# A change to a kernel

A Trainium2 kernel in raw Bass. Each change is traced through the code before it is run; then its result is given, and at the end why.

## The inputs

From the reference program:

~~~python
D_MODEL = 1024
BATCH = 1
SEQ = 256
DEPTH = 2
PLE_DIM = 256
NORM_EPS = 1e-6
MASK_VALUE = -1e30
SWA_Q_HEADS = 8
SWA_KV_HEADS = 2
SWA_HEAD_DIM = 64
SWA_WINDOW = 128
ROT_DIM = SWA_HEAD_DIM // 4
ROPE_THETA = 500000.0
GLA_HEADS = 4
GLA_DK = 64
GLA_DV = 128
GLA_GATE_RANK = 16
GLA_GATE_NORM = 16.0
GLA_CHUNK = 64
GDN_HEADS = 4
GDN_DK = 128
GDN_DV = 128
GDN_CONV = 4
GDN_CHUNK = 64
N_BRANCH = 3
N_GROUPS = 4
EXPERTS_PER_GROUP = 8
N_EXPERTS = N_GROUPS * EXPERTS_PER_GROUP
EXPERT_FF = 512
TOP_K = 2
MOE_BLOCK = 128
SWA_Q = SWA_Q_HEADS * SWA_HEAD_DIM
SWA_KV = SWA_KV_HEADS * SWA_HEAD_DIM
GLA_K = GLA_HEADS * GLA_DK
GLA_V = GLA_HEADS * GLA_DV
GDN_K = GDN_HEADS * GDN_DK
GDN_V = GDN_HEADS * GDN_DV
GDN_QKV = 2 * GDN_K + GDN_V
IN_SPLITS = (SWA_Q, SWA_KV, SWA_KV,
             GLA_K, GLA_K, GLA_V, GLA_GATE_RANK, GLA_V,
             GDN_QKV, GDN_HEADS, GDN_HEADS, GDN_V,
             N_BRANCH * D_MODEL)
IN_DIM = sum(IN_SPLITS)
~~~

The reference program's inputs, by name, type and shape:

~~~text
x: float32 [1, 256, 1024]
p: float32 [2, 1, 256, 256]
positions: int32 [1, 256]
attn_norm: float32 [2, 1024]
w_in: float32 [2, 1024, 7448]
q_norm: float32 [2, 64]
k_norm: float32 [2, 64]
sinks: float32 [2, 8]
gla_wa2: float32 [2, 16, 256]
gla_ba: float32 [2, 256]
gla_norm: float32 [2, 128]
gdn_conv: float32 [2, 4, 1536]
gdn_a_log: float32 [2, 4]
gdn_dt_bias: float32 [2, 4]
gdn_norm: float32 [2, 128]
w_br_a: float32 [2, 512, 1024]
w_br_b: float32 [2, 512, 1024]
w_br_c: float32 [2, 512, 1024]
w_o: float32 [2, 1024, 1024]
ffn_norm: float32 [2, 1024]
w_coarse: float32 [2, 1024, 4]
b_coarse: float32 [2, 4]
w_fine: float32 [2, 1024, 32]
b_fine: float32 [2, 32]
w_gate_e: float32 [2, 32, 1024, 512]
w_up_e: float32 [2, 32, 1024, 512]
w_down_e: float32 [2, 32, 512, 1024]
ple_norm: float32 [2, 1024]
w_ple_gate: float32 [2, 1024, 1024]
w_ple: float32 [2, 256, 1024]
~~~

## The kernel

This version passes the check below. Parts that the changes do not touch are left out, as marked.

~~~python
from contextlib import ExitStack
import numpy as np
import concourse.bass as bass
from concourse import mybir
F32 = mybir.dt.float32
I32 = mybir.dt.int32
ALU = mybir.AluOpType
ACT = mybir.ActivationFunctionType
AX = mybir.AxisListType
P = 128
D = 1024
SEQ = 256
T = SEQ // P
KT = D // P
EPS = 1e-6
BIG = 1e30
HEADS_A, KV_A, HD_A = 8, 2, 64
QK_A = (HEADS_A + KV_A) * HD_A
ROT = HD_A // 4
HALF = ROT // 2
H = 4
DK_B = 64
CHUNK = 64
RANK = 16
E = 32
GROUPS = 4
PER_GROUP = E // GROUPS
PAIRS = E // 2
FF = 512
FT = FF // P
CAP = 64
ROUNDS_MAX = 32
ROUNDS_LIMIT = PAIRS + 2 * SEQ // (CAP + 1)
PLE = 256
SLOT = 8 * 520
C_AQ, C_AK, C_BQ, C_BK, C_BV, C_LR, C_BR = 0, 512, 768, 1024, 1280, 1792, 1808
C_CQKV, C_BETA, C_CG, C_GATE = 2320, 3856, 3864, 4376
STATIC = [
# ... lines 39 to 48 left out
 J_GA0, J_WA, J_GA1, J_WO0, J_WO1, J_ROUTER, J_PG0, J_PG1, J_PLE) = range(24)
BEFORE_MOE = J_ROUTER + 1
NS = len(STATIC)
# ... lines 52 to 54 left out
LEVELS = 6
def _tables():
    t = {}
    t["ident"] = _s == _c
    t["causal"] = (_s <= _c) & _same
    t["after"] = (_s > _c) & _same
    t["chunk0"] = np.broadcast_to(_s < CHUNK, (P, P))
    t["chunk1"] = np.broadcast_to(_s >= CHUNK, (P, P))
    t["not_causal_big"] = np.where((_s <= _c) & _same, 0.0, BIG)
    for l in range(LEVELS):
        b = 1 << l
        t[f"level{l}"] = (_s // (2 * b) == _c // (2 * b)) & (_s // b % 2 == 0) & (_c // b % 2 == 1)
    t["ones"] = np.ones((P, P))
    t["before"] = _s < _c
    t["swa0"] = np.where(_c <= _s, 0.0, -BIG)
    k = np.arange(2 * P)[None, :]
    t["swa1"] = np.where((k > _s) & (k <= _s + P), 0.0, -BIG)
    t["pair_diag"] = (_s // DK_B) == (k // P)
    t["iota64"] = np.broadcast_to(np.arange(CAP), (P, CAP))
    t["iota32"] = np.broadcast_to(np.arange(ROUNDS_MAX), (P, ROUNDS_MAX))
    t["desc32"] = np.broadcast_to(E - np.arange(E), (P, E))
    t["desc4"] = np.broadcast_to(GROUPS - np.arange(GROUPS), (P, GROUPS))
    inv = (1.0 / (np.float32(500000.0) ** (np.arange(0, ROT, 2, dtype=np.float32) / np.float32(ROT))))
    t["inv_freq"] = np.broadcast_to(inv.astype(np.float32), (P, HALF))
    t["eps"] = np.full((P, 1), EPS)
    t["eps4"] = np.full((P, 1), 4 * EPS)
    t["one"] = np.ones((P, 1))
    at, off, parts = {}, 0, []
    for name, a in t.items():
        at[name] = (off, a.shape[1])
        off += a.shape[1]
        parts.append(np.asarray(a, np.float32))
    return at, np.concatenate(parts, 1)
TABLE_AT, TABLES = _tables()
ROWS = {"qk_gain": QK_A, "gla_norm": 128, "gdn_norm": 128, "sinks": HEADS_A, "dt_bias": H, "a_log": H,
        "b_router": 36}
ROW_AT, _o = {}, 0
for _n, _w in ROWS.items():
    ROW_AT[_n] = (_o, _w)
    _o += _w
ROW_N = _o
COLS = {"attn_norm": KT, "ffn_norm": KT, "ple_norm": KT, "conv": 48}
# ... lines 97 to 100 left out
COL_N = _o
class Signal:
    def __init__(self, sem, per):
        self.sem, self.per = sem, per
    def at(self, layer, k):
        return layer * self.per + k
def build(nc, a):
    with ExitStack() as ctx:
        _build(nc, a, ctx)
def _build(nc, a, ctx):
    L_N = a["x_layers"]
    def sb(name, shape, dt=F32):
        return ctx.enter_context(nc.sbuf_tensor(name, shape, dt))
    def signal(name, per=1):
        return Signal(ctx.enter_context(nc.semaphore(name)), per)
# ... lines 116 to 125 left out
    posi = sb("posi", [P, T], I32)
    small = sb("small", [P, 512])
    big_a = sb("big_a", [P, 14848])
    ps = ctx.enter_context(nc.psum_tensor("ps", [P, 8, 512], F32))
    class Arena:
        def __init__(self, ap):
            self.ap, self.off, self.size = ap, 0, ap.shape[1]
        def take(self, *dims, at=None):
            n = int(np.prod(dims))
            off = self.off if at is None else at
            if at is None:
                self.off += n
            assert off + n <= self.size, (off + n, self.size)
            v = self.ap[:, off:off + n]
            if len(dims) == 2:
                return v.rearrange("p (a b) -> p a b", a=dims[0])
            if len(dims) == 3:
                return v.rearrange("p (a b c) -> p a b c", a=dims[0], b=dims[1])
            return v
    A = Arena(big_a[:, :])
    scratch = Arena(ring[:, 3:6, :].rearrange("p s n -> p (s n)"))
    def table(name):
        o, n = TABLE_AT[name]
        return tab[:, o:o + n]
    def row(name):
        o, n = ROW_AT[name]
        return rows[:, o:o + n]
    def col(name):
        o, n = COL_AT[name]
        return cols[:, o:o + n]
    ident = table("ident")
    causal, after = table("causal"), table("after")
# ... lines 158 to 169 left out
    kg = scratch.take(T, 512)
    kd = scratch.take(T, 512)
    decT = scratch.take(T, 4, P)
    AT = scratch.take(T, 4, P)
    lower = scratch.take(T, 4, P)
    X = scratch.take(T, 4, P)
    XT = scratch.take(T, 4, P)
    Pm = scratch.take(T, 4, P)
    attG = scratch.take(T, 4, P)
    vnew = scratch.take(T, 512)
# ... lines 180 to 186 left out
    def in_h(i):
        return h_flat[:, 512 * i:512 * (i + 1)].rearrange("p (t n) -> p t n", t=T)
# ... lines 189 to 204 left out
    M = Arena(big_a[:, :])
# ... lines 206 to 237 left out
    def sm(*dims):
        n = int(np.prod(dims))
        v = small[:, so[0]:so[0] + n]
        so[0] += n
        assert so[0] <= 512
        if len(dims) == 2:
            return v.rearrange("p (a b) -> p a b", a=dims[0])
        if len(dims) == 3:
            return v.rearrange("p (a b c) -> p a b c", a=dims[0], b=dims[1])
        return v
# ... lines 248 to 252 left out
    beta = sm(T, H)
# ... lines 254 to 256 left out
    expG = sm(T, 4, H)
    negG = sm(T, H)
    betaG = sm(T, H)
# ... lines 260 to 263 left out
    den = sm(T, HEADS_A)
    esink = sm(T, HEADS_A)
    ra = [sm(T, 10, HALF) for _ in range(1)][0]
    so2 = sb("rope_tmp", [P, 3, T, 10, HALF])
    sso = sm(T, H)
    gmx = sm(T)
    m1 = sm(T)
# ... lines 271 to 275 left out
    pk = sm(T)
    s_tab = signal("tables_loaded")
    s_x0 = signal("x_loaded")
    s_par = signal("params_loaded", 3)
    s_par_used = signal("params_used")
    s_pin = signal("ple_input_loaded")
    s_slot = [signal(f"slot{i}_loaded") for i in range(6)]
    s_static_used = signal("static_chunk_used", NS)
# ... lines 284 to 309 left out
    s_trc_p = signal("c_transposed", 4)
    s_trc = signal("c_transposed_taken", 4)
    s_qd = signal("q_decayed")
# ... lines 313 to 322 left out
    s_wu_p = signal("w_u_products", T)
    s_wu = signal("w_u_ready", T)
    s_ws = signal("w_state", 3)
    s_vn = signal("v_new_ready", 4)
# ... lines 327 to 337 left out
    s_mg = signal("merge_added", 12)
# ... lines 339 to 363 left out
    s_mT = signal("merged_taken", 4)
# ... lines 365 to 395 left out
    def plan(eng, L, at, lo, hi):
        return eng.value_load(tbl[0:1, bass.ds(L * 64 + at, 1)], min_val=lo, max_val=hi)
    block = ctx.enter_context(nc.Block())
    def slot_view(j):
        name, c0, n = STATIC[j]
        kt = {"w_br_a": 4, "w_br_b": 4, "w_br_c": 4, "w_ple": 2}.get(name, KT)
        return ring[:, j % 3, 0:kt * n].rearrange("p (k n) -> p k n", k=kt)
    def chunk_used(L, j):
        return L * NS + 3 + j + 1
    def slot_loaded(L, j):
        return 16 * (L * (NS // 3 + PAIRS) + j // 3 + 1 + (PAIRS if j >= BEFORE_MOE else 0))
    def pair_loaded(L, c, pair):
        if c < 3:
            return 16 * (L * (NS // 3 + PAIRS) + BEFORE_MOE // 3 + pair + 1)
        return 16 * (L * PAIRS + pair + 1)
    @block.sync
    def _(sp):
        sp.dma_start(tab[:, :], a["tables"]).then_inc(s_tab.sem, 16)
        sp.dma_start(posi[:, :], a["positions"].rearrange("(t p) -> p t", p=P),
                     allow_slow_non_contiguous=True).then_inc(s_tab.sem, 16)
        sp.dma_start(x[:, :, :], a["x"].rearrange("(t p) d -> p t d", p=P)).then_inc(s_x0.sem, 16)
        moe = {"w_gate_e": a["w_gate_e"].rearrange("l e (p k) n -> (l e) p (k n)", k=KT),
               "w_up_e": a["w_up_e"].rearrange("l e (p k) n -> (l e) p (k n)", k=KT),
               "w_down_e": a["w_down_e"].rearrange("l e (p k) n -> (l e) p (k n)", k=FT)}
        def one(ap, i):
            return ap[bass.ds(i, 1)]
        with sp.Fori(0, L_N) as L:
            sp.wait_ge(s_par_used.sem, s_par_used.at(L, 1))
            sp.dma_start(cols[:, :], one(a["cols"], L).rearrange("l p n -> (l p) n")).then_inc(s_par.sem, 16)
            sp.dma_start(rows[:, :], one(a["rows"], L).rearrange("l n -> (l n)").partition_broadcast(P)
                         ).then_inc(s_par.sem, 16)
            sp.dma_start(wa2[:, :], one(a["wa2"], L).rearrange("l k n -> (l k) n")).then_inc(s_par.sem, 16)
            def load_static(j):
                name, c0, n = STATIC[j]
                kt = slot_view(j).shape[1]
                src = one(a[name], L)[:, :, c0:c0 + n].rearrange("l (p k) n -> (l p) k n", k=kt)
                sp.dma_start(slot_view(j), src).then_inc(s_slot[j % 3].sem, 16)
            for j in range(BEFORE_MOE):
                if j != J_AQ:
                    sp.wait_ge(s_static_used.sem, chunk_used(L, j - 2 if j == J_BK else j - 3))
                load_static(j)
            def load_pair(i, c):
                name = ("w_gate_e", "w_up_e", "w_down_e")[c // 2]
                src = one(moe[name], L * E + 2 * i + c % 2).rearrange("l p n -> (l p) n")
                sp.dma_start(ring[:, c, 0:4096], src).then_inc(s_slot[c].sem, 16)
            for c in range(3):
                sp.wait_ge(s_static_used.sem, chunk_used(L, BEFORE_MOE + c - 3))
                load_pair(0, c)
            sp.wait_ge(s_mT.sem, s_mT.at(L, 4))
            for c in range(3, 6):
                load_pair(0, c)
            sp.wait_ge(s_tbl.sem, L + 1)
            total = plan(sp, L, ROUNDS_MAX + PAIRS - 1, 1, 4096)
            with sp.Fori(1, PAIRS) as i:
                done = plan(sp, L, ROUNDS_MAX - 1 + i, 1, 4096)
                for s, c in ((s_gate, 0), (s_gate, 1), (s_up, 2), (s_up, 3), (s_down, 4), (s_down, 5)):
                    if c % 2 == 0:
                        sp.wait_ge(s.sem, done)
                    load_pair(i, c)
            sp.wait_ge(s_gate.sem, total)
            load_static(J_PG0)
            load_static(J_PG1)
            sp.wait_ge(s_up.sem, total)
            load_static(J_PLE)
        for t in range(T):
            sp.wait_ge(s_pg.sem, 4 * L_N + (3 if t == 0 else 4))
            sp.dma_start(a["out"].rearrange("(t p) d -> p t d", p=P)[:, t, :], x[:, t, :]).then_inc(s_out.sem, 16)
        sp.wait_ge(s_out.sem, 16 * T)
    @block.gpsimd
    def _(pool):
        pool.memset(blrT[:, :], 1.0).then_inc(s_zero.sem, 1)
        with pool.Fori(0, L_N) as L:
            for l in range(LEVELS):
                for t in range(T):
                    if l == 0:
                        pool.wait_ge(s_A.sem, s_A.at(L, t + 1))
                    else:
                        pool.wait_ge(s_P_p.sem, s_P_p.at(L, 2 * (l - 1) + t + 1))
                    pool.tensor_tensor(lower[:, t], AT[:, t],
                                       table(f"level{l}").unsqueeze(1).broadcast_to([P, 4, P]),
                                       ALU.mult).then_inc(s_lv.sem, 1)
            pool.wait_ge(s_wo.sem, s_wo.at(L, 1))
            pool.dma_start(pin, a["p"][bass.ds(L, 1)].rearrange("l (t p) n -> p (l t) n", p=P)
                           ).then_inc(s_pin.sem, 16)
            pool.memset(ye, 0.0)
            pool.memset(selwT, 0.0).then_inc(s_init.sem, 1)
    @block.tensor
    def _(pe):
        mm = nc.tensor.matmul
        tr = nc.tensor.transpose
        for c in range(3):
            pe.sem_inc(s_static_used.sem, 1)
        pe.sem_inc(s_swT_p.sem, 1)
        pe.wait_ge(s_tab.sem, 32)
        with pe.Fori(0, L_N) as L:
            def transpose_h(n):
                for t in range(T):
                    pe.wait_ge(s_h.sem, s_h.at(L, n * T + t + 1))
                    for q in range(2):
                        for k in range(4):
                            last = tr(ps[:, 4 + 2 * t + q, k * P:(k + 1) * P], h[:, t, 4 * q + k:D:KT], ident)
                        last.then_inc(s_hTp.sem, 1)
            def token_major(j, t, bank, c0, n, at=0):
                w = slot_view(j)
                for k in range(w.shape[1]):
                    last = mm(ps[:, bank, at:at + n], hT[:, k, t * P:(t + 1) * P], w[:, k, c0:c0 + n],
                              start=(k == 0), stop=(k == w.shape[1] - 1))
                return last
            def need(j):
                pe.wait_ge(s_slot[j % 3].sem, slot_loaded(L, j))
            transpose_h(0)
            pe.wait_ge(s_hT.sem, s_hT.at(L, 4))
            def channel_group(g):
                need(J_CQ + g)
                w = slot_view(J_CQ + g)
                if g == 2:
                    pe.wait_ge(s_conv_y.sem, s_conv_y.at(L, 1))
                for m in range(4):
                    b = (0 if g % 2 == 0 else 6) + m // 2
                    for k in range(KT):
                        last = mm(ps[:, b, (m % 2) * SEQ:(m % 2 + 1) * SEQ], w[:, k, m * P:(m + 1) * P],
                                  hT[:, k, :], start=(k == 0), stop=(k == KT - 1))
                last.then_inc(s_static_used.sem, 1)
            def conv_transposes(g):
                pe.wait_ge(s_conv_s.sem, s_conv_s.at(L, g + 1))
                if g:
                    pe.wait_ge(s_ct.sem, s_ct.at(L, g))
                for t in range(T):
                    for m in range(4):
                        last = tr(ps[:, 2 + t, m * P:(m + 1) * P], conv_y[:, m, t * P:(t + 1) * P], ident)
                last.then_inc(s_ct_p.sem, 1)
# ... lines 527 to 564 left out
            def c_transposes(i, src, b, ready):
                ready()
                for t in range(T):
                    for hh in range(H):
                        last = tr(ps[:, b + t, hh * P:(hh + 1) * P], src[:, t, hh * P:(hh + 1) * P], ident)
                last.then_inc(s_trc_p.sem, 1)
            def k_ready():
                pe.wait_ge(s_kqn.sem, L + 1)
                pe.wait_ge(s_pj_act.sem, s_pj_act.at(L, 1))
                pe.wait_ge(s_G.sem, s_G.at(L, 2))
# ... lines 575 to 580 left out
            def kb_ready():
                pe.wait_ge(s_kb.sem, L + 1)
                pe.wait_ge(s_pj_dve.sem, s_pj_dve.at(L, 2))
            c_transposes(1, tmpk, 4, kb_ready)
            def q_ready():
                pe.wait_ge(s_trc.sem, s_trc.at(L, 1))
# ... lines 587 to 600 left out
            def qd_ready():
                pe.wait_ge(s_qd.sem, L + 1)
            c_transposes(3, ct[:, :, 0:512], 6, qd_ready)
            units = [(J_BK, 0), (J_BK, 1), (J_AQ, 0), (J_AQ, 1)]
            def unit(i):
                j, t = units[i]
                if t == 0:
                    need(j)
                    pe.wait_ge(s_pj_act.sem, s_pj_act.at(L, 2 + i // 2))
                last = token_major(j, t, t, 0, 512)
                if t == 1:
                    last.then_inc(s_static_used.sem, 1)
# ... lines 613 to 644 left out
            for t in range(T):
# ... lines 646 to 649 left out
                for hh in range(H):
                    last = mm(ps[:, 4 + t, hh * P:(hh + 1) * P], XT[:, t, hh, :],
                              ct[:, t, 1024 + hh * P:1024 + (hh + 1) * P], start=True, stop=True)
                last.then_inc(s_wu_p.sem, 1)
            def scan(n):
                t, r = n // 2, CHUNK * (n % 2)
                if n:
                    pe.wait_ge(s_S.sem, s_S.at(L, n))
                    m = CHUNK if r == 0 else P
                    for hh in range(H):
                        last = mm(ps[0:m, 6, hh * P:(hh + 1) * P], wT[:, hh, t * P:t * P + m], Sc[:, hh, :],
                                  start=True, stop=True)
                    last.then_inc(s_ws.sem, 1)
                if n == 0:
                    pe.wait_ge(s_wu.sem, s_wu.at(L, 2))
                if n:
                    for hh in range(H):
                        mm(ps[r:r + CHUNK, 2 + t, hh * P:(hh + 1) * P], qdT_c[:, hh, t * P + r:t * P + r + CHUNK],
                           Sc[:, hh, :], start=(hh == 0), stop=(hh == H - 1), skip_group_check=True)
                pe.wait_ge(s_vn.sem, s_vn.at(L, n + 1))
                if n < 3:
                    for hh in range(H):
                        last = mm(ps[:, 7, hh * P:(hh + 1) * P], kd[r:r + CHUNK, t, hh * P:(hh + 1) * P],
                                  vnew[r:r + CHUNK, t, hh * P:(hh + 1) * P], start=True, stop=True)
                    last.then_inc(s_ds.sem, 1)
                if r:
                    for half in range(2):
                        o = CHUNK * half
                        for hh in range(H):
                            last = mm(ps[o:o + CHUNK, 2 + t, hh * P:(hh + 1) * P], attG[:, t, hh, o:o + CHUNK],
                                      vnew[:, t, hh * P:(hh + 1) * P],
                                      start=(t == 0 and half == 0 and hh == 0), stop=(hh == H - 1), skip_group_check=True)
                    last.then_inc(s_oc.sem, 1)
            def gla_state_product(n):
                t, r = n // 2, CHUNK * (n % 2)
                b = 1 - n % 2
                if n == 2:
                    pe.wait_ge(s_Sb.sem, s_Sb.at(L, 1))
                for g in range(2):
                    last = mm(ps[:, b, g * 256:(g + 1) * 256], kdb[r:r + CHUNK, t, g * P:(g + 1) * P],
                              bt[r:r + CHUNK, t, 512 + g * 256:512 + (g + 1) * 256], start=True, stop=True)
                last.then_inc(s_du_p.sem, 1)
            scan(0)
            pe.wait_ge(s_lar.sem, L + 1)
            for t in range(T):
                mm(ps[:, 0, t * 256:(t + 1) * 256], causal, la[:, t, :], start=True, stop=True)
            for t in range(T):
# ... lines 697 to 725 left out
            for t in range(T):
# ... lines 727 to 740 left out
                last.then_inc(s_oc.sem, 1)
            def y_transposes(n):
                pe.wait_ge(s_y.sem, s_y.at(L, n + 1))
                for t in range(T):
                    for k in range(4):
                        last = tr(ps[:, 6 + t, k * P:(k + 1) * P], y_of[n][:, t, k:512:4], ident)
                last.then_inc(s_yT_p.sem, 1)
            def merge_gates(n, jg):
                need(jg)
                for t in range(T):
                    if n:
                        pe.wait_ge(s_mg.sem, s_mg.at(L, 4 * n + t - 1))
                    last = token_major(jg, t, t, 0, 512)
                last.then_inc(s_static_used.sem, 1)
            def branch_product(t, f, jg):
                w = slot_view(jg + 1)
                for k in range(4):
                    last = mm(ps[:, 2 + t, :], yT[:, k, t * P:(t + 1) * P], w[:, k, f * 512:(f + 1) * 512],
                              start=(k == 0), stop=(k == 3))
                return last
            def merge_first(n, jg):
                need(jg + 1)
                pe.wait_ge(s_yT.sem, s_yT.at(L, n + 1))
                for t in range(T):
                    branch_product(t, 0, jg).then_inc(s_gt_p.sem, 1)
            def merge_second(n, jg):
                need(jg + 2)
                pe.wait_ge(s_mg.sem, s_mg.at(L, 4 * n + 1))
                token_major(jg + 2, 0, 0, 0, 512)
                branch_product(0, 1, jg).then_inc(s_gt_p.sem, 1)
                pe.wait_ge(s_mg.sem, s_mg.at(L, 4 * n + 2))
                branch_product(1, 1, jg).then_inc(s_static_used.sem, 1)
                token_major(jg + 2, 1, 1, 0, 512).then_inc(s_static_used.sem, 1)
            merge_gates(0, J_GC0)
            y_transposes(0)
            merge_first(0, J_GC0)
            merge_second(0, J_GC0)
# ... lines 778 to 782 left out
                tr(ps[:, 6, t * P:(t + 1) * P], aq[:, t, 512:640], ident)
                last = tr(ps[:, 6, 256 + t * P:256 + (t + 1) * P], kswap[:, t, :], ident)
            last.then_inc(s_tra_p.sem, 1)
            merge_gates(1, J_GB0)
            def score(hh, t, out):
                r = HD_A * (hh % 2)
                kv = hh // (HEADS_A // KV_A)
                keys = (kTa if kv == hh % 2 else kTb)[r:r + HD_A, 0:P * (t + 1)]
                return mm(out, qT_a[r:r + HD_A, hh // 2, t * P:(t + 1) * P], keys, start=True, stop=True)
            pe.wait_ge(s_tra.sem, L + 1)
            for hh in range(HEADS_A):
                last = score(hh, 0, ps[:, 4 + hh % 2, (hh // 2) * P:(hh // 2 + 1) * P])
            last.then_inc(s_sc_p.sem, 1)
            y_transposes(1)
            merge_first(1, J_GB0)
            pe.wait_ge(s_sc.sem, s_sc.at(L, 1))
            for hh in range(HEADS_A):
                b = (6, 4)[hh % 2] + hh // 4
                last = score(hh, 1, ps[:, b, (hh // 2 % 2) * SEQ:(hh // 2 % 2 + 1) * SEQ])
            last.then_inc(s_sc_p.sem, 1)
            merge_second(1, J_GB0)
            merge_gates(2, J_GA0)
            pe.wait_ge(s_pe.sem, L + 1)
            for i in range(6):
                if i >= 4:
# ... lines 808 to 818 left out
                                  start=(kb == 0), stop=(kb == t))
                last.then_inc(s_pv.sem, 1)
            y_transposes(2)
            merge_first(2, J_GA0)
            merge_second(2, J_GA0)
            pe.wait_ge(s_mg.sem, s_mg.at(L, 12))
            for t in range(T):
                for q in range(2):
                    for k in range(4):
                        last = tr(ps[:, 4 + 2 * t + q, k * P:(k + 1) * P], merged[:, t, 4 * q + k:D:KT], ident)
                    last.then_inc(s_mT_p.sem, 1)
            pe.wait_ge(s_mT.sem, s_mT.at(L, 4))
            for f in range(2):
                need(J_WO0 + f)
                for t in range(T):
                    token_major(J_WO0 + f, t, 2 * f + t, 0, 512).then_inc((s_wo, s_static_used)[t].sem, 1)
            transpose_h(1)
            pe.wait_ge(s_hT.sem, s_hT.at(L, 8))
            need(J_ROUTER)
            for t in range(T):
                last = token_major(J_ROUTER, t, 6, 0, 36, at=64 * t)
            last.then_inc(s_static_used.sem, 1)
            pe.wait_ge(s_init.sem, L + 1)
            for t in range(T):
# ... lines 843 to 849 left out
            mm(ps[:, 7, 2 * E:3 * E], table("ones"), chosen[:, 0, :], start=True, stop=False)
            mm(ps[:, 7, 2 * E:3 * E], table("ones"), chosen[:, 1, :], start=False, stop=True).then_inc(s_pos_p.sem, 1)
            def gather():
                for k in range(KT):
                    for t in range(T):
                        last = mm(ps[:, 4 + k // 4, (k % 4) * P:(k % 4 + 1) * P], h[:, t, k:D:KT],
                                  sel[:, t].rearrange("p j s -> p (j s)"), start=(t == 0), stop=(t == T - 1))
                last.then_inc(s_ga.sem, 1)
            def scatter():
                for t in range(T):
                    for f in range(2):
                        last = mm(ps[:, 2 * t + f, :], selwT[:, t * P:(t + 1) * P], ye[:, f * 512:(f + 1) * 512],
                                  start=False, stop=False, skip_group_check=True)
                return last
# ... lines 864 to 919 left out
            for f in range(2):
                need(J_PG0 + f)
                for t in range(T):
# ... lines 923 to 927 left out
                    if t == 1:
                        last.then_inc(s_static_used.sem, 1)
                    for k in range(2):
                        last = mm(ps[:, b + 1, :], pinT[:, k, t * P:(t + 1) * P], w[:, k, f * 512:(f + 1) * 512],
                                  start=(k == 0), stop=(k == 1))
                    last.then_inc((s_pg_p if i < 3 else s_static_used).sem, 1)
    @block.scalar
    def _(act):
        def fn(*args, **kw):
            return nc.scalar.activation(*args, **kw)
        eps, one = table("eps"), table("one")
        def table_of(function):
            fn(warm[:, 0:1], one, function)
        act.wait_ge(s_trig.sem, 1)
        fn(cossin[:, :, :, :], cossin[:, :, :, :], ACT.Sin).then_inc(s_trigd.sem, 1)
        act.sem_inc(s_swT.sem, 1)
        act.sem_inc(s_hg.sem, 1)
        act.sem_inc(s_ye.sem, 1)
        act.wait_ge(s_x0.sem, 16)
        with act.Fori(0, L_N) as L:
            def rms_of_x(n):
                for t in range(T):
                    if n == 0:
                        act.wait_ge(s_pg.sem, 4 * L + 3 + t)
                    else:
                        act.wait_ge(s_x.sem, s_x.at(L, (n - 1) * T + t + 1))
                    fn(h[:, t, :], x[:, t, :], ACT.Square, accum_out=ss[:, t:t + 1])
                    act.drain()
                    fn(rms[:, t:t + 1], ss[:, t:t + 1], ACT.Sqrt, scale=1.0 / D, bias=eps).then_inc(s_ss.sem, 1)
            rms_of_x(0)
            table_of(ACT.Tanh)
            act.wait_ge(s_par.sem, 48 * (L + 1))
            fn(nea, row("a_log"), ACT.Exp)
            for g in range(3):
                act.wait_ge(s_conv_y.sem, s_conv_y.at(L, g + 1))
                fn(conv_e, conv_y, ACT.Tanh, scale=0.5).then_inc(s_conv_e.sem, 1)
                if g == 2:
                    act.wait_ge(s_static_used.sem, chunk_used(L, J_CG))
                    fn(ba.rearrange("p t n -> p (t n)"), ps[:, 6, 0:16], ACT.Copy).then_inc(s_beta_e.sem, 1)
                    fn(cg, ps[:, 4:6, :], ACT.Tanh, scale=0.5).then_inc(s_gexp.sem, 1)
# ... lines 968 to 970 left out
                fn(ct[:, :, g * 512:(g + 1) * 512], ps[:, 2:4, :], ACT.Copy, scale=0.5
                   ).then_inc(s_ct.sem, 1)
            act.wait_ge(s_static_used.sem, chunk_used(L, J_BVT))
            act.wait_ge(s_zero.sem, 1)
            fn(blrT[0:RANK, :], ps[0:RANK, 7, 0:SEQ], ACT.Copy)
# ... lines 976 to 980 left out
            act.wait_ge(s_nsq.sem, L + 1)
            fn(ssq, ssq, ACT.Sqrt, bias=eps).then_inc(s_nr.sem, 1)
            act.wait_ge(s_G_p.sem, L + 1)
            fn(expG.rearrange("p t a h -> p (t a h)"), ps[:, 6, 64:96], ACT.Exp).then_inc(s_G.sem, 1)
            fn(negG, ps[:, 6, 64:96].rearrange("p (t a) -> p t a", t=T)[:, :, 0:4], ACT.Copy, scale=-1.0
               ).then_inc(s_G.sem, 1)
            act.wait_ge(s_static_used.sem, chunk_used(L, J_BR))
            fn(br, ps[:, 4:6, :], ACT.Tanh, scale=0.5).then_inc(s_gexp.sem, 1)
            def take_c(i, dst, b):
                act.wait_ge(s_trc_p.sem, s_trc_p.at(L, i + 1))
                for t in range(T):
                    last = fn(dst[:, :, t * P:(t + 1) * P], ps[:, b + t, :].rearrange("p (h n) -> p h n", h=H),
                              ACT.Copy)
                last.then_inc(s_trc.sem, 1)
            take_c(0, kT_c, 6)
            act.drain()
            for t in range(T):
                act.wait_ge(s_dm.sem, s_dm.at(L, t + 1))
                for hh in range(H):
                    last = fn(decT[:, t, hh, :], decT[:, t, hh, :], ACT.Exp, bias=negG[:, t, hh:hh + 1])
                last.then_inc(s_dec.sem, 1)
            act.wait_ge(s_static_used.sem, chunk_used(L, J_AKV))
            fn(aq[:, :, 512:768], ps[:, 0:2, 0:256], ACT.Copy)
            fn(bt[:, :, 0:256], ps[:, 0:2, 256:512], ACT.Copy).then_inc(s_pj_act.sem, 1)
# ... lines 1005 to 1007 left out
            for l in range(LEVELS):
# ... lines 1009 to 1013 left out
                if l in (1, 3):
                    act.wait_ge(s_static_used.sem, chunk_used(L, J_BK + l // 2))
                    if l == 1:
                        last = fn(bt[:, :, 256:768], ps[:, 0:2, :], ACT.Copy)
# ... lines 1018 to 1024 left out
            for t in range(T):
                act.wait_ge(s_wu_p.sem, s_wu_p.at(L, t + 1))
                act.wait_ge(s_trc.sem, s_trc.at(L, 4))
                fn(wT[:, :, t * P:(t + 1) * P], ps[:, 2 + t, :].rearrange("p (h n) -> p h n", h=H), ACT.Copy)
                fn(u[:, t, :], ps[:, 4 + t, :], ACT.Copy).then_inc(s_wu.sem, 1)
            act.wait_ge(s_b_p.sem, L + 1)
            fn(eb.rearrange("p t n -> p (t n)"), ps[:, 0, :], ACT.Exp)
            fn(enb.rearrange("p t n -> p (t n)"), ps[:, 0, :], ACT.Exp, scale=-1.0)
# ... lines 1033 to 1037 left out
            def o_norm(n):
                act.wait_ge(s_on.sem, s_on.at(L, n + 1))
                fn(sso, sso, ACT.Sqrt, scale=4.0 / P, bias=table("eps4")).then_inc(s_onr.sem, 1)
            table_of(ACT.Sqrt)
            o_norm(0)
            o_norm(1)
            act.wait_ge(s_asq.sem, L + 1)
            fn(ssa, ssa, ACT.Sqrt, scale=1.0 / HD_A, bias=eps).then_inc(s_ar.sem, 1)
            def take_yT(n):
                act.wait_ge(s_yT_p.sem, s_yT_p.at(L, n + 1))
                for t in range(T):
                    last = fn(yT[:, :, t * P:(t + 1) * P], ps[:, 6 + t, :].rearrange("p (k n) -> p k n", k=4), ACT.Copy)
                last.then_inc(s_yT.sem, 1)
            def gate(i):
                if i % 4 < 3:
                    act.wait_ge(s_gt_p.sem, s_gt_p.at(L, 3 * (i // 4) + i % 4 + 1))
                else:
                    act.wait_ge(s_static_used.sem, chunk_used(L, J_GC1 + 3 * (i // 4)))
                if i >= 2:
                    act.wait_ge(s_mg.sem, s_mg.at(L, i - 1))
                fn(tmpA[:, i % 2, :], ps[:, i % 2, :], ACT.Tanh, scale=0.5).then_inc(s_gt_e.sem, 1)
            table_of(ACT.Tanh)
# ... lines 1060 to 1117 left out
            for i in range(4):
                if i < 3:
                    act.wait_ge(s_pg_p.sem, s_pg_p.at(L, i + 1))
                else:
                    act.wait_ge(s_static_used.sem, chunk_used(L, J_PLE))
                fn(gtmp[:, i % 2, :], ps[:, 2 * (i % 2), :], ACT.Tanh, scale=0.5).then_inc(s_pg_e.sem, 1)
            table_of(ACT.Sqrt)
    @block.vector
    def _(dve):
        v = nc.vector
        tt, ts, stt = v.tensor_tensor, v.tensor_scalar, v.scalar_tensor_tensor
        def over(ap, shape):
            return ap.broadcast_to(shape)
        dve.sem_inc(s_par_used.sem, 1)
        for _i in range(4):
            dve.sem_inc(s_pg.sem, 1)
        dve.wait_ge(s_tab.sem, 32)
        trig = so2[:, :, :, :, :].rearrange("p a t h n -> p (a t h n)")
        n_trig = 2 * T * HALF
        posf, kf2, ang2 = trig[:, 0:T], trig[:, 16:16 + n_trig], trig[:, 64:64 + n_trig]
        kf = kf2.rearrange("p (w t n) -> p w t n", w=2, t=T)
        ang = ang2.rearrange("p (w t n) -> p w t n", w=2, t=T)
        v.tensor_copy(posf, posi[:, :])
        dve.drain()
        for w in range(2):
            tt(ang[:, w], over(posf.unsqueeze(2), [P, T, HALF]), over(table("inv_freq").unsqueeze(1), [P, T, HALF]),
               ALU.mult)
        dve.drain()
        for w in range(2):
# ... lines 1147 to 1160 left out
        dve.drain()
        ts(cossin[:, :, :, :], ang, 3.1415925, -3.1415925, ALU.min, ALU.max).then_inc(s_trig.sem, 1)
        v.memset(base_f[:, :], 0.0)
        dve.wait_ge(s_x0.sem, 16)
        dve.wait_ge(s_trigd.sem, 1)
        with dve.Fori(0, L_N) as L:
            def normed(n, t):
                dve.wait_ge(s_ss.sem, s_ss.at(L, n * T + t + 1))
                v.reciprocal(rstd[:, t:t + 1], rms[:, t:t + 1])
                dve.drain()
                ts(h[:, t, :], x[:, t, :], rstd[:, t:t + 1], None, ALU.mult).then_inc(s_h.sem, 1)
            def take_hT(n, gain):
                if n == 0:
                    dve.wait_ge(s_par.sem, 48 * (L + 1))
                for q in range(4):
                    t, half = divmod(q, 2)
                    dve.wait_ge(s_hTp.sem, s_hTp.at(L, 4 * n + q + 1))
                    tt(hT[:, 4 * half:4 * half + 4, t * P:(t + 1) * P],
                       ps[:, 4 + q, :].rearrange("p (k n) -> p k n", k=4),
                       over(col(gain)[:, 4 * half:4 * half + 4].unsqueeze(2), [P, 4, P]), ALU.mult
                       ).then_inc(s_hT.sem, 1)
            def twice_gated(out, half_tanh, gated):
                return stt(out=out, in0=half_tanh, scalar=1.0, in1=gated, op0=ALU.add, op1=ALU.mult)
# ... lines 1184 to 1187 left out
            def conv(g):
                b = 0 if g % 2 == 0 else 6
                dve.wait_ge(s_static_used.sem, chunk_used(L, J_CQ + g))
                if g:
                    dve.wait_ge(s_ct_p.sem, s_ct_p.at(L, g))
# ... lines 1193 to 1224 left out
            def heads(ap):
                return ap.rearrange("p t (h n) -> p t h n", n=P)
# ... lines 1227 to 1239 left out
            qc, kc, vc = ct[:, :, 0:512], ct[:, :, 512:1024], ct[:, :, 1024:1536]
            def by_head(out, in0, scale, **kw):
                return tt(heads(out), heads(in0), over(scale.unsqueeze(3), [P, T, H, P]), ALU.mult)
            by_head(kc, kc, ssq[:, :, 4:8])
            by_head(qc, qc, ssq[:, :, 0:4]).then_inc(s_kqn.sem, 1)
            dve.drain()
            by_head(tmpk, kc, beta).then_inc(s_kb.sem, 1)
            by_head(vc, vc, beta)
            dve.wait_ge(s_gexp.sem, s_gexp.at(L, 2))
            twice_gated(br, br, ps[:, 4:6, :]).then_inc(s_pj_dve.sem, 1)
            dve.wait_ge(s_G.sem, s_G.at(L, 2))
            tt(betaG, beta, expG[:, :, 0, :], ALU.mult)
            dve.drain()
            by_head(kg, kc, betaG)
            by_head(kd, kc, expG[:, :, 1, :])
            for t in range(T):
                dve.wait_ge(s_Gr_p.sem, s_Gr_p.at(L, t + 1))
                tt(decT[:, t], ps[:, 2 + t, :].rearrange("p (h n) -> p h n", h=H),
                   over(table("not_causal_big").unsqueeze(1), [P, 4, P]), ALU.subtract).then_inc(s_dm.sem, 1)
            for t in range(T):
                dve.wait_ge(s_dec.sem, s_dec.at(L, t + 1))
                dve.wait_ge(s_A_p.sem, s_A_p.at(L, t + 1))
                tt(AT[:, t], ps[:, 2 + t, :].rearrange("p (h n) -> p h n", h=H), decT[:, t], ALU.mult
                   ).then_inc(s_A.sem, 1)
            for t in range(T):
                dve.wait_ge(s_at_p.sem, s_at_p.at(L, t + 1))
                tt(attG[:, t], ps[:, 4 + t, :].rearrange("p (h n) -> p h n", h=H), decT[:, t], ALU.mult
                   ).then_inc(s_at.sem, 1)
            dve.wait_ge(s_trc_p.sem, s_trc_p.at(L, 3))
            by_head(qc, qc, expG[:, :, 0, :]).then_inc(s_qd.sem, 1)
            for l in range(LEVELS):
                for t in range(T):
                    dve.wait_ge(s_D_p.sem, s_D_p.at(L, 2 * l + t + 1))
# ... lines 1273 to 1276 left out
                    tt(XT[:, t], XT[:, t] if l else idb, ps[:, 4 + t, :].rearrange("p (h n) -> p h n", h=H),
                       ALU.subtract).then_inc(s_X.sem, 1)
                dve.drain()
            def scan_v(n):
                t, r = n // 2, CHUNK * (n % 2)
                rs = slice(r, r + CHUNK)
                if n == 0:
                    dve.wait_ge(s_wu.sem, s_wu.at(L, 2))
                    v.tensor_copy(vnew[rs, t, :], u[rs, t, :]).then_inc(s_vn.sem, 1)
                else:
                    dve.wait_ge(s_ws.sem, s_ws.at(L, n))
                    tt(vnew[rs, t, :], u[rs, t, :], ps[rs, 6, :], ALU.subtract).then_inc(s_vn.sem, 1)
            def scan_S(n):
                t = n // 2
                dve.wait_ge(s_ds.sem, s_ds.at(L, n + 1))
                new = ps[:, 7, :].rearrange("p (h n) -> p h n", h=H)
                if n == 0:
                    v.tensor_copy(Sc, new).then_inc(s_S.sem, 1)
                else:
                    tt(Sc, Sc, over(expG[:, t, 2 + n % 2, :].unsqueeze(2), [P, H, P]), ALU.mult)
                    dve.drain()
                    tt(Sc, Sc, new, ALU.add).then_inc(s_S.sem, 1)
                dve.drain()
# ... lines 1300 to 1357 left out
            def merge(i):
                f, t = (i % 4) // 2, i % 2
                e = tmpA[:, t, :]
                dve.wait_ge(s_gt_e.sem, s_gt_e.at(L, i + 1))
                dst = merged[:, t, f * 512:(f + 1) * 512]
                if i < 4:
                    twice_gated(dst, e, ps[:, 2 + t, :]).then_inc(s_mg.sem, 1)
                else:
                    twice_gated(e, e, ps[:, 2 + t, :])
                    dve.drain()
                    tt(dst, dst, e, ALU.add).then_inc(s_mg.sem, 1)
# ... lines 1369 to 1462 left out
            def first_max(dst, vals, top, desc):
                for t in range(T):
                    stt(out=dst[:, t, :], in0=vals[:, t, :], scalar=top[:, t:t + 1], in1=desc, op0=ALU.is_equal,
                        op1=ALU.mult)
                dve.drain()
                v.tensor_reduce(pk, dst, AX.X, ALU.max)
                dve.drain()
                tt(dst, dst, over(pk.unsqueeze(2), [P, T, E]), ALU.is_equal)
                dve.drain()
# ... lines 1472 to 1503 left out
            def select(dst, pair, offset):
                for t in range(T):
                    last = stt(out=dst[:, t], in0=over(posm[:, t, bass.ds(pair * 2, 2)].unsqueeze(2), [P, 2, CAP]),
                               scalar=offset, in1=over(table("iota64").unsqueeze(1), [P, 2, CAP]),
                               op0=ALU.subtract, op1=ALU.is_equal)
                return last
# ... lines 1510 to 1548 left out
            def take_gathered():
                for half in range(2):
                    last = tt(xgT[:, 4 * half:4 * half + 4, :], ps[:, 4 + half, :].rearrange("p (k n) -> p k n", k=4),
                              over(col("ffn_norm")[:, 4 * half:4 * half + 4].unsqueeze(2), [P, 4, P]), ALU.mult)
                last.then_inc(s_xg.sem, 1)
# ... lines 1554 to 1605 left out
def kernel(**inputs):
# ... lines 1607 to 1609 left out
    L = i["w_in"].shape[0]
    def by_feature(g):
        return g.reshape(L, P, -1)
    conv = i["gdn_conv"].transpose(0, 2, 1).reshape(L, 12, P, 4).transpose(0, 2, 1, 3).reshape(L, P, 48)
    arrays = {
# ... lines 1615 to 1620 left out
        "rows": np.concatenate([np.tile(i["q_norm"], (1, HEADS_A)), np.tile(i["k_norm"], (1, KV_A)), i["gla_norm"],
# ... lines 1622 to 1632 left out
    for name, v in arrays.items():
        v = np.ascontiguousarray(v)
        feed[f"in_{name}"] = v
        a[name] = nc.dram_tensor(f"in_{name}", v.shape, mybir.dt.from_np(v.dtype), kind="ExternalInput").ap()
    a["out"] = nc.dram_tensor("out_x", (SEQ, D), F32, kind="ExternalOutput").ap()
# ... lines 1638 to 1641 left out
~~~

## The check

Each version is built for the chip and then run in the instruction-level simulator with its race detector on. The run must end, and the outputs must be finite and agree with the reference within bounds. A version can fail by a data race, a semaphore race, a deadlock, NaN or inf, wrong values, a read of memory that it has not written, or a refusal by the build. The simulator fills memory that was never written with NaN and refuses most reads of bytes that still belong to an earlier tile.

## Change 1, to the kernel above

~~~diff
--- before.py
+++ after.py
@@ -74,8 +74,6 @@
     t["iota32"] = np.broadcast_to(np.arange(ROUNDS_MAX), (P, ROUNDS_MAX))
     t["desc32"] = np.broadcast_to(E - np.arange(E), (P, E))
     t["desc4"] = np.broadcast_to(GROUPS - np.arange(GROUPS), (P, GROUPS))
-    inv = (1.0 / (np.float32(500000.0) ** (np.arange(0, ROT, 2, dtype=np.float32) / np.float32(ROT))))
-    t["inv_freq"] = np.broadcast_to(inv.astype(np.float32), (P, HALF))
     t["eps"] = np.full((P, 1), EPS)
     t["eps4"] = np.full((P, 1), 4 * EPS)
     t["one"] = np.ones((P, 1))
@@ -86,6 +84,7 @@
         parts.append(np.asarray(a, np.float32))
     return at, np.concatenate(parts, 1)
 TABLE_AT, TABLES = _tables()
+INV_FREQ = (1.0 / (np.float32(500000.0) ** (np.arange(0, ROT, 2, dtype=np.float32) / np.float32(ROT)))).astype(np.float32)
 ROWS = {"qk_gain": QK_A, "gla_norm": 128, "gdn_norm": 128, "sinks": HEADS_A, "dt_bias": H, "a_log": H,
         "b_router": 36}
 ROW_AT, _o = {}, 0
@@ -264,6 +263,7 @@
     den = sm(T, HEADS_A)
     esink = sm(T, HEADS_A)
     ra = [sm(T, 10, HALF) for _ in range(1)][0]
+    inv_freq = sb("inv_freq", [P, HALF])
     so2 = sb("rope_tmp", [P, 3, T, 10, HALF])
     sso = sm(T, H)
     gmx = sm(T)
@@ -276,6 +276,7 @@
     pk = sm(T)
     s_tab = signal("tables_loaded")
     s_x0 = signal("x_loaded")
+    s_posi = signal("positions_loaded")
     s_par = signal("params_loaded", 3)
     s_par_used = signal("params_used")
     s_pin = signal("ple_input_loaded")
@@ -410,10 +411,10 @@
         return 16 * (L * PAIRS + pair + 1)
     @block.sync
     def _(sp):
+        sp.dma_start(posi[:, :], a["positions"].rearrange("(t p) -> p t", p=P),
+                     allow_slow_non_contiguous=True).then_inc(s_posi.sem, 16)
+        sp.dma_start(x[:, :, :], a["x"].rearrange("(t p) d -> p t d", p=P)).then_inc(s_x0.sem, 16)
         sp.dma_start(tab[:, :], a["tables"]).then_inc(s_tab.sem, 16)
-        sp.dma_start(posi[:, :], a["positions"].rearrange("(t p) -> p t", p=P),
-                     allow_slow_non_contiguous=True).then_inc(s_tab.sem, 16)
-        sp.dma_start(x[:, :, :], a["x"].rearrange("(t p) d -> p t d", p=P)).then_inc(s_x0.sem, 16)
         moe = {"w_gate_e": a["w_gate_e"].rearrange("l e (p k) n -> (l e) p (k n)", k=KT),
                "w_up_e": a["w_up_e"].rearrange("l e (p k) n -> (l e) p (k n)", k=KT),
                "w_down_e": a["w_down_e"].rearrange("l e (p k) n -> (l e) p (k n)", k=FT)}
@@ -486,7 +487,7 @@
         for c in range(3):
             pe.sem_inc(s_static_used.sem, 1)
         pe.sem_inc(s_swT_p.sem, 1)
-        pe.wait_ge(s_tab.sem, 32)
+        pe.wait_ge(s_tab.sem, 16)
         with pe.Fori(0, L_N) as L:
             def transpose_h(n):
                 for t in range(T):
@@ -660,8 +661,6 @@
                         last = mm(ps[0:m, 6, hh * P:(hh + 1) * P], wT[:, hh, t * P:t * P + m], Sc[:, hh, :],
                                   start=True, stop=True)
                     last.then_inc(s_ws.sem, 1)
-                if n == 0:
-                    pe.wait_ge(s_wu.sem, s_wu.at(L, 2))
                 if n:
                     for hh in range(H):
                         mm(ps[r:r + CHUNK, 2 + t, hh * P:(hh + 1) * P], qdT_c[:, hh, t * P + r:t * P + r + CHUNK],
@@ -690,6 +689,7 @@
                               bt[r:r + CHUNK, t, 512 + g * 256:512 + (g + 1) * 256], start=True, stop=True)
                 last.then_inc(s_du_p.sem, 1)
             scan(0)
+            pe.wait_ge(s_wu.sem, s_wu.at(L, 2))
             pe.wait_ge(s_lar.sem, L + 1)
             for t in range(T):
                 mm(ps[:, 0, t * 256:(t + 1) * 256], causal, la[:, t, :], start=True, stop=True)
@@ -745,13 +745,14 @@
                     for k in range(4):
                         last = tr(ps[:, 6 + t, k * P:(k + 1) * P], y_of[n][:, t, k:512:4], ident)
                 last.then_inc(s_yT_p.sem, 1)
-            def merge_gates(n, jg):
-                need(jg)
-                for t in range(T):
-                    if n:
-                        pe.wait_ge(s_mg.sem, s_mg.at(L, 4 * n + t - 1))
-                    last = token_major(jg, t, t, 0, 512)
-                last.then_inc(s_static_used.sem, 1)
+            def merge_gate(n, jg, t):
+                if t == 0:
+                    need(jg)
+                if n:
+                    pe.wait_ge(s_mg.sem, s_mg.at(L, 4 * n + t - 1))
+                last = token_major(jg, t, t, 0, 512)
+                if t == T - 1:
+                    last.then_inc(s_static_used.sem, 1)
             def branch_product(t, f, jg):
                 w = slot_view(jg + 1)
                 for k in range(4):
@@ -771,7 +772,8 @@
                 pe.wait_ge(s_mg.sem, s_mg.at(L, 4 * n + 2))
                 branch_product(1, 1, jg).then_inc(s_static_used.sem, 1)
                 token_major(jg + 2, 1, 1, 0, 512).then_inc(s_static_used.sem, 1)
-            merge_gates(0, J_GC0)
+            merge_gate(0, J_GC0, 0)
+            merge_gate(0, J_GC0, 1)
             y_transposes(0)
             merge_first(0, J_GC0)
             merge_second(0, J_GC0)
@@ -783,17 +785,18 @@
                 tr(ps[:, 6, t * P:(t + 1) * P], aq[:, t, 512:640], ident)
                 last = tr(ps[:, 6, 256 + t * P:256 + (t + 1) * P], kswap[:, t, :], ident)
             last.then_inc(s_tra_p.sem, 1)
-            merge_gates(1, J_GB0)
+            merge_gate(1, J_GB0, 0)
+            merge_gate(1, J_GB0, 1)
             def score(hh, t, out):
                 r = HD_A * (hh % 2)
                 kv = hh // (HEADS_A // KV_A)
                 keys = (kTa if kv == hh % 2 else kTb)[r:r + HD_A, 0:P * (t + 1)]
                 return mm(out, qT_a[r:r + HD_A, hh // 2, t * P:(t + 1) * P], keys, start=True, stop=True)
             pe.wait_ge(s_tra.sem, L + 1)
+            y_transposes(1)
             for hh in range(HEADS_A):
                 last = score(hh, 0, ps[:, 4 + hh % 2, (hh // 2) * P:(hh // 2 + 1) * P])
             last.then_inc(s_sc_p.sem, 1)
-            y_transposes(1)
             merge_first(1, J_GB0)
             pe.wait_ge(s_sc.sem, s_sc.at(L, 1))
             for hh in range(HEADS_A):
@@ -801,7 +804,7 @@
                 last = score(hh, 1, ps[:, b, (hh // 2 % 2) * SEQ:(hh // 2 % 2 + 1) * SEQ])
             last.then_inc(s_sc_p.sem, 1)
             merge_second(1, J_GB0)
-            merge_gates(2, J_GA0)
+            merge_gate(2, J_GA0, 0)
             pe.wait_ge(s_pe.sem, L + 1)
             for i in range(6):
                 if i >= 4:
@@ -819,18 +822,20 @@
                                   start=(kb == 0), stop=(kb == t))
                 last.then_inc(s_pv.sem, 1)
             y_transposes(2)
+            merge_gate(2, J_GA0, 1)
             merge_first(2, J_GA0)
             merge_second(2, J_GA0)
-            pe.wait_ge(s_mg.sem, s_mg.at(L, 12))
-            for t in range(T):
+            for t in range(T):
+                pe.wait_ge(s_mg.sem, s_mg.at(L, 11 + t))
                 for q in range(2):
                     for k in range(4):
                         last = tr(ps[:, 4 + 2 * t + q, k * P:(k + 1) * P], merged[:, t, 4 * q + k:D:KT], ident)
                     last.then_inc(s_mT_p.sem, 1)
-            pe.wait_ge(s_mT.sem, s_mT.at(L, 4))
             for f in range(2):
                 need(J_WO0 + f)
                 for t in range(T):
+                    if f == 0:
+                        pe.wait_ge(s_mT.sem, s_mT.at(L, 2 * t + 2))
                     token_major(J_WO0 + f, t, 2 * f + t, 0, 512).then_inc((s_wo, s_static_used)[t].sem, 1)
             transpose_h(1)
             pe.wait_ge(s_hT.sem, s_hT.at(L, 8))
@@ -943,6 +948,7 @@
         act.sem_inc(s_swT.sem, 1)
         act.sem_inc(s_hg.sem, 1)
         act.sem_inc(s_ye.sem, 1)
+        act.wait_ge(s_tab.sem, 16)
         act.wait_ge(s_x0.sem, 16)
         with act.Fori(0, L_N) as L:
             def rms_of_x(n):
@@ -954,6 +960,7 @@
                     fn(h[:, t, :], x[:, t, :], ACT.Square, accum_out=ss[:, t:t + 1])
                     act.drain()
                     fn(rms[:, t:t + 1], ss[:, t:t + 1], ACT.Sqrt, scale=1.0 / D, bias=eps).then_inc(s_ss.sem, 1)
+            table_of(ACT.Sqrt)
             rms_of_x(0)
             table_of(ACT.Tanh)
             act.wait_ge(s_par.sem, 48 * (L + 1))
@@ -1121,7 +1128,6 @@
                 else:
                     act.wait_ge(s_static_used.sem, chunk_used(L, J_PLE))
                 fn(gtmp[:, i % 2, :], ps[:, 2 * (i % 2), :], ACT.Tanh, scale=0.5).then_inc(s_pg_e.sem, 1)
-            table_of(ACT.Sqrt)
     @block.vector
     def _(dve):
         v = nc.vector
@@ -1131,7 +1137,9 @@
         dve.sem_inc(s_par_used.sem, 1)
         for _i in range(4):
             dve.sem_inc(s_pg.sem, 1)
-        dve.wait_ge(s_tab.sem, 32)
+        for n in range(HALF):
+            v.memset(inv_freq[:, n:n + 1], float(INV_FREQ[n]))
+        dve.wait_ge(s_posi.sem, 16)
         trig = so2[:, :, :, :, :].rearrange("p a t h n -> p (a t h n)")
         n_trig = 2 * T * HALF
         posf, kf2, ang2 = trig[:, 0:T], trig[:, 16:16 + n_trig], trig[:, 64:64 + n_trig]
@@ -1140,7 +1148,7 @@
         v.tensor_copy(posf, posi[:, :])
         dve.drain()
         for w in range(2):
-            tt(ang[:, w], over(posf.unsqueeze(2), [P, T, HALF]), over(table("inv_freq").unsqueeze(1), [P, T, HALF]),
+            tt(ang[:, w], over(posf.unsqueeze(2), [P, T, HALF]), over(inv_freq[:, :].unsqueeze(1), [P, T, HALF]),
                ALU.mult)
         dve.drain()
         for w in range(2):
@@ -1163,6 +1171,7 @@
         v.memset(base_f[:, :], 0.0)
         dve.wait_ge(s_x0.sem, 16)
         dve.wait_ge(s_trigd.sem, 1)
+        dve.wait_ge(s_tab.sem, 16)
         with dve.Fori(0, L_N) as L:
             def normed(n, t):
                 dve.wait_ge(s_ss.sem, s_ss.at(L, n * T + t + 1))
@@ -1248,25 +1257,25 @@
             dve.wait_ge(s_gexp.sem, s_gexp.at(L, 2))
             twice_gated(br, br, ps[:, 4:6, :]).then_inc(s_pj_dve.sem, 1)
             dve.wait_ge(s_G.sem, s_G.at(L, 2))
-            tt(betaG, beta, expG[:, :, 0, :], ALU.mult)
-            dve.drain()
-            by_head(kg, kc, betaG)
-            by_head(kd, kc, expG[:, :, 1, :])
             for t in range(T):
                 dve.wait_ge(s_Gr_p.sem, s_Gr_p.at(L, t + 1))
                 tt(decT[:, t], ps[:, 2 + t, :].rearrange("p (h n) -> p h n", h=H),
                    over(table("not_causal_big").unsqueeze(1), [P, 4, P]), ALU.subtract).then_inc(s_dm.sem, 1)
+            tt(betaG, beta, expG[:, :, 0, :], ALU.mult)
+            dve.drain()
+            by_head(kg, kc, betaG)
+            by_head(kd, kc, expG[:, :, 1, :])
             for t in range(T):
                 dve.wait_ge(s_dec.sem, s_dec.at(L, t + 1))
                 dve.wait_ge(s_A_p.sem, s_A_p.at(L, t + 1))
                 tt(AT[:, t], ps[:, 2 + t, :].rearrange("p (h n) -> p h n", h=H), decT[:, t], ALU.mult
                    ).then_inc(s_A.sem, 1)
+            dve.wait_ge(s_trc_p.sem, s_trc_p.at(L, 3))
+            by_head(qc, qc, expG[:, :, 0, :]).then_inc(s_qd.sem, 1)
             for t in range(T):
                 dve.wait_ge(s_at_p.sem, s_at_p.at(L, t + 1))
                 tt(attG[:, t], ps[:, 4 + t, :].rearrange("p (h n) -> p h n", h=H), decT[:, t], ALU.mult
                    ).then_inc(s_at.sem, 1)
-            dve.wait_ge(s_trc_p.sem, s_trc_p.at(L, 3))
-            by_head(qc, qc, expG[:, :, 0, :]).then_inc(s_qd.sem, 1)
             for l in range(LEVELS):
                 for t in range(T):
                     dve.wait_ge(s_D_p.sem, s_D_p.at(L, 2 * l + t + 1))
@@ -1281,8 +1290,8 @@
                 t, r = n // 2, CHUNK * (n % 2)
                 rs = slice(r, r + CHUNK)
                 if n == 0:
-                    dve.wait_ge(s_wu.sem, s_wu.at(L, 2))
-                    v.tensor_copy(vnew[rs, t, :], u[rs, t, :]).then_inc(s_vn.sem, 1)
+                    dve.wait_ge(s_wu_p.sem, s_wu_p.at(L, 1))
+                    v.tensor_copy(vnew[rs, t, :], ps[rs, 4, :]).then_inc(s_vn.sem, 1)
                 else:
                     dve.wait_ge(s_ws.sem, s_ws.at(L, n))
                     tt(vnew[rs, t, :], u[rs, t, :], ps[rs, 6, :], ALU.subtract).then_inc(s_vn.sem, 1)
~~~

### Trace

1. The hunks, in order.
- a. `inv_freq` leaves `TABLES`; host constant `INV_FREQ`; new SBUF tensor `inv_freq` [128, 8]; new semaphore `s_posi`.
- b. SP: order becomes posi (`s_posi`), x (`s_x0`), tab (`s_tab`).
- c. PE: `s_tab` wait 32 → 16.
- d. PE: `s_wu >= at(L, 2)` moves from inside `scan(0)` to after it; banks 2, 3, 7.
- e. PE: `merge_gates` is split into `merge_gate(n, jg, t)`; banks 0, 1; `s_mg`, `s_static_used`.
- f. PE: `y_transposes(1)` (banks 6, 7) moves before the t = 0 scores (banks 4, 5).
- g. PE: `merge_gate(2, J_GA0, 1)` (bank 1) moves after `y_transposes(2)`.
- h. PE: `s_mg` wait per t, 11 + t; `s_mT` wait per t, 2t + 2.
- i. ACT: new `s_tab >= 16`; `table_of(ACT.Sqrt)` moves from the end of the layer to its start; `warm`.
- j. DVE: eight memsets of `inv_freq`; `s_posi >= 16`; `s_tab >= 16` before the loop.
- k. DVE: `betaG`, `kg`, `kd` move after the `decT` loop; the `qc` scaling moves before the `attG` loop.
- l. DVE `scan_v(0)`: waits on `s_wu_p >= at(L, 1)` and copies from `ps[rs, 4, :]` instead of `u`.

2. Load semaphores (a, b, c, i, j). `s_tab` now has one DMA, so 16 means the whole table has landed; PE, ACT and DVE each wait for 16. `s_posi` has one DMA and DVE waits for 16 before `v.tensor_copy(posf, posi[:, :])`. GpSimd reads `table(f"level{l}")` behind `s_A`, which DVE raises inside its loop, after `dve.wait_ge(s_tab.sem, 16)`. DVE lines 1147 to 1160 are left out. All printed table reads stay covered.

3. `inv_freq` (j). Is it written before it is read? The memsets cover columns 0 to 7, all of HALF = 8, fp32 in SBUF, legal on VectorE. After them come `v.tensor_copy(posf, ...)` and `dve.drain()`, then the `tt(ang[:, w], ...)`. The drain closes the same-engine read-after-write. The growth is 32 bytes against 32 bytes removed from the tables.

4. `table_of(ACT.Sqrt)` (i). It reads `one` from `tab`, behind `act.wait_ge(s_tab.sem, 16)`, and writes `warm[:, 0:1]`. The next write of `warm` is `table_of(ACT.Tanh)`, with the `act.drain()` of `rms_of_x(0)` between them. In layer 1 the previous `warm` write lies in the earlier layer, in lines partly left out.

5. `scan_v(0)` (l), layer 0. With n = 0: t = 0, r = 0, `rs` = partitions 0 to 63.
- PE writes `ps[:, 4 + t, hh * P:(hh + 1) * P]` and for t = 0 ends with `last.then_inc(s_wu_p.sem, 1)`, so `s_wu_p` = 1.
- DVE: `dve.wait_ge(s_wu_p.sem, s_wu_p.at(L, 1))` passes at 1, then reads `ps[0:64, 4, :]`. The data dependency on PE is met and the bytes equal what `u[0:64, 0, :]` held.
- ACT, t = 0: `act.wait_ge(s_wu_p.sem, s_wu_p.at(L, t + 1))` passes at the same value 1. `s_trc >= at(L, 4)` is ACT's own count from its earlier `take_c` calls. It copies bank 2 to `wT`, then runs `fn(u[:, t, :], ps[:, 4 + t, :], ACT.Copy)`, a read of bank 4 on partitions 0 to 127.

6. Does anything order the DVE read of bank 4 against the ACT read of bank 4? The removed wait `s_wu >= at(L, 2)` put the DVE copy after both ACT copies, and that copy read SBUF. Now DVE waits only on PE. ACT does not wait on `s_vn`; its printed loop has two waits only. DVE arrives from the level loop, whose last `s_X` increment for each t comes before PE's products on `XT` for that t, so it cannot follow the `u` copy of that t. The DVE lines 1300 onward are left out, but PE's `scan(0)` is the next PE work after the products and waits on `s_vn`. The two reads share bank 4 in quadrants 0 and 1 (partitions 0 to 63). The Trainium skill, "PSUM — Partial Sum Buffer", states that any two engines on one bank and 32-partition quadrant at once raise a collision error, a ScalarE read against a VectorE read included, and that colliding readers mostly get wrong data. Both engines are released by the same increment with no edge between them: an unordered PSUM bank conflict, in each layer.

7. `scan(0)` without the `s_wu` wait (d). For n = 0, PE waits on `s_vn >= 1` and writes bank 7 from `kd` and `vnew`; `if r:` is false, so banks 2 and 3 are untouched. The last printed write of bank 7 before it is `c_transposes(3, ..., 6, ...)`, read by ACT's fourth `take_c`. Before, `s_wu` = 2 implied `s_trc` = 4. Now PE's chain runs through `s_vn` to `s_wu_p` only; the PE waits at lines 613 to 649 are left out, so coverage of bank 7 is not settled here. Writes to banks 2 and 3 in `scan(1)` come after the moved `s_wu` wait, and `scan_v(1)` reads `u` behind `s_ws`, which PE raises after that wait.

8. DVE reorder (k). `betaG` keeps `s_G >= 2` ahead and its `dve.drain()`. The `qc` scaling keeps `s_trc_p >= at(L, 3)`, meaning PE has finished transposing the unscaled q. Could `s_trc_p` = 3 depend on `s_at`? `q_ready` prints only `s_trc >= at(L, 1)`; the lines after it are left out. `s_qd` rising earlier lets PE write banks 6 and 7 with no new printed reader there.

9. Merge order (e, f, g). The number and order of `s_static_used` increments are unchanged: between `merge_gate(2, J_GA0, 0)` and `merge_gate(2, J_GA0, 1)` the printed code raises `s_pv` and `s_yT_p` only. The waits for n = 2 are `s_mg` ≥ 7 and ≥ 8, matching merges i = 6 and 7 on banks 0 and 1. `y_transposes(1)` writes bank 6 after `pe.wait_ge(s_tra.sem, L + 1)`, which covers the readers of the attention transposes.

10. Per-t waits (h). Merge i = 10 has f = 1, t = 0 and raises `s_mg` to 11; i = 11 raises it to 12. So `merged[:, 0]` is complete at 11 and its transposes go to banks 4 and 5, which `merge` does not touch. For the output projection, f = 0, t = 0 waits `s_mT` ≥ 2 and writes bank 0; it follows the t = 1 transposes and hence `s_mg` ≥ 12, which frees banks 0 to 3. Banks 2 and 3 for f = 1 come after `s_mT` ≥ 4. These hold.

11. Weighing. Steps 2 to 4 and 8 to 10 close on printed waits or rest on lines left out. Step 6 shows a VectorE read and a ScalarE read of bank 4, partitions 0 to 63, with no ordering on any schedule, first met in layer 0 after the w and u products. The bank 7 write of step 7 is only possible and comes later. The forecast is a data race in the form of a PSUM bank conflict.

Verdict before the run: it fails with a data race (chance of passing: 22 in 100).

### Result

The version failed with a data race.

~~~text
PsumBankConflict: PSUM bank conflict (core 0): Activation READ(ps) and the earlier DVE READ(ps) both use PSUM bank 4, partitions 0-31, and nothing orders them: the earlier instruction is DVE instruction #133 and engine Activation is only synchronized with DVE instructions through #132.
Prior Instruction I-2581 : DVE TensorCopy wait:S[w_u_products]>=R[DVE_tmp_2456] out=[dt.float32@ring_set+22720:[[24960, 64], [1, 512]]] in=[dt.float32@ps_set+2048:[[4096, 64], [1, 512]]]  update:S[v_new_ready]++1
Current Instruction I-2061 : ACT Activation out=[dt.float32@big_a_set+5120:[[14848, 128], [1, 512]]] in=[dt.float32@ps_set+2048:[[4096, 128], [1, 512]], 0, 1, 0] func=ActivationFunctionType.Copy  update:S[w_u_ready]++1
~~~

## Trying a fix

Step 6 found this fault: DVE #133 is `scan_v(0)`'s copy, and ACT, synchronized only through #132, is the `u` copy of bank 4. ACT must wait for `s_vn`, keeping DVE's early PSUM read. Step 7's bank 7 gap gets an `s_trc` wait.

~~~diff
--- before.py
+++ after.py
@@ -666,4 +666,6 @@
                         mm(ps[r:r + CHUNK, 2 + t, hh * P:(hh + 1) * P], qdT_c[:, hh, t * P + r:t * P + r + CHUNK],
                            Sc[:, hh, :], start=(hh == 0), stop=(hh == H - 1), skip_group_check=True)
+                if n == 0:
+                    pe.wait_ge(s_trc.sem, s_trc.at(L, 4))
                 pe.wait_ge(s_vn.sem, s_vn.at(L, n + 1))
                 if n < 3:
@@ -1034,4 +1036,6 @@
                 act.wait_ge(s_trc.sem, s_trc.at(L, 4))
                 fn(wT[:, :, t * P:(t + 1) * P], ps[:, 2 + t, :].rearrange("p (h n) -> p h n", h=H), ACT.Copy)
+                if t == 0:
+                    act.wait_ge(s_vn.sem, s_vn.at(L, 1))
                 fn(u[:, t, :], ps[:, 4 + t, :], ACT.Copy).then_inc(s_wu.sem, 1)
             act.wait_ge(s_b_p.sem, L + 1)
~~~

ACT's bank 4 read now follows DVE's. The next `s_vn` increment needs `s_ws`, behind PE's `s_wu` wait, so the count is safe. No printed wait closes a cycle, and `s_trc` = 4 already preceded ACT's copies. The remaining risk is a hidden fault in the reordered merge or score work, where readers and waits are left out. Passing is more likely than not. Chance of passing: 72 in 100.

The patched version passed the check.

The pass confirms the `s_vn` wait as a cure in the simulator; the patched version was not run on a chip. DVE keeps its early copy from PSUM, and ScalarE's t = 0 `u` copy, with the work behind it, now waits for that copy to finish. The `s_trc` wait guards a gap guessed from left-out lines: no run tested that hunk alone, so its need is not proven, and it may be redundant.

## Why change 1 failed

The rule comes from the Trainium skill, "PSUM — Partial Sum Buffer": two engines must not access one bank and 32-partition quadrant at once, read against read included. In the passing kernel the `vnew` copy read `u` in SBUF behind `s_wu >= at(L, 2)`, so it never touched the bank.

A run on a chip would be harmed whenever the reads overlap: that page reports a collision error and mostly wrong data for readers (not run here).

The trace in hindsight. Steps 5 and 6 decided it, and what they say of the two readers, the shared release and the missing edge holds. Steps 2 and 4 to 10 rested in part on left-out lines; in steps 5 and 7 that includes the later `take_c` calls, of which only `take_c(0, kT_c, 6)` is printed. Step 10 says that its waits hold, but the instructions that raise `s_mT` are not printed. Step 7 gives `scan(1)` writes to banks 2 and 3; with `t = 0` it writes only bank 2 of those two. Step 9 puts merges 6 and 7 on banks 0 and 1; `merge` reads `ps[:, 2 + t, :]`, so banks 2 and 3, and it is the gates that those merges wait for through `s_gt_e` that read banks 0 and 1. Neither slip changes the verdict. Step 7's doubt about the bank 7 write in `scan(0)` is not settled by the run, because the patched version adds an `s_trc` wait there. The same pass leaves the DVE reorder of step 8 and the per-t waits of step 10 without complaint.

To carry over. When a change makes an engine read a matmul result straight from PSUM instead of from its SBUF copy, list the other engines that read or write that bank and quadrant and find what orders the accesses, directly or through other engines. Two readers released by the same TensorE increment are not ordered with each other by that increment.
